# A change to a kernel

A Trainium2 kernel in Tile. Each change is traced through the code before it is run; then its result is given, and at the end why.

## The inputs

From the reference program:

~~~python
D_MODEL = 1024
BATCH = 1
SEQ = 1024
DEPTH = 2
HEAD_DIM = 64
BLOCK = 128
WINDOW = 128
GRID_W = 64
A_HEADS = 6
A_KV_HEADS = 2
B_HEADS = 6
B_KV_HEADS = 2
C_HEADS = 6
C_V_DIM = 2 * HEAD_DIM
X_HEADS = 4
MEM_LEN = 256
REL_HEADS = 6
REL_BUCKETS = 32
REL_MAX_DIST = 128
ROPE_THETA = 10000.0
EPS = 1e-6
NEG_INF = -1e30
N_EVEN = (DEPTH + 1) // 2
N_ODD = DEPTH // 2
EVEN_MIX = (A_HEADS + B_HEADS + X_HEADS) * HEAD_DIM
ODD_MIX = C_HEADS * C_V_DIM + X_HEADS * HEAD_DIM
EVEN_SPLITS = (A_HEADS * HEAD_DIM, A_KV_HEADS * HEAD_DIM, A_KV_HEADS * HEAD_DIM,
               B_HEADS * HEAD_DIM, B_KV_HEADS * HEAD_DIM, B_KV_HEADS * HEAD_DIM,
               X_HEADS * HEAD_DIM, EVEN_MIX)
ODD_SPLITS = (C_HEADS * HEAD_DIM, C_HEADS * HEAD_DIM, C_HEADS * HEAD_DIM, C_HEADS * HEAD_DIM,
              C_HEADS * C_V_DIM, X_HEADS * HEAD_DIM, ODD_MIX)
EVEN_IN = sum(EVEN_SPLITS)
ODD_IN = sum(ODD_SPLITS)
kernel_name = "hybrid_window_axial_diff_encoder"
def setup_inputs(seed: int = 0) -> dict:
    key = jax.random.key(seed)
    ks = jax.random.split(key, 21)
    f32 = jnp.float32
    nrm = lambda k, shape, s: jax.random.normal(k, shape, f32) * s
    gain = lambda k, shape: 1.0 + 0.02 * jax.random.normal(k, shape, f32)
    dinv = D_MODEL ** -0.5
    return {
        "x": nrm(ks[0], (BATCH, SEQ, D_MODEL), 1.0),
        "mem": nrm(ks[1], (BATCH, MEM_LEN, D_MODEL), 1.0),
        "rel_bias": nrm(ks[2], (REL_BUCKETS, REL_HEADS), 0.5),
        "mem_norm": gain(ks[3], (D_MODEL,)),
        "final_norm": gain(ks[4], (D_MODEL,)),
        "even_norm": gain(ks[5], (N_EVEN, D_MODEL)),
        "even_w_in": nrm(ks[6], (N_EVEN, D_MODEL, EVEN_IN), dinv),
        "even_sink": nrm(ks[7], (N_EVEN, A_HEADS), 1.0),
        "even_q_norm": gain(ks[8], (N_EVEN, HEAD_DIM)),
        "even_k_norm": gain(ks[9], (N_EVEN, HEAD_DIM)),
        "even_w_mem_kv": nrm(ks[10], (N_EVEN, D_MODEL, 2 * X_HEADS * HEAD_DIM), dinv),
        "even_w_out": nrm(ks[11], (N_EVEN, EVEN_MIX, D_MODEL), EVEN_MIX ** -0.5),
        "odd_norm": gain(ks[12], (N_ODD, D_MODEL)),
        "odd_w_in": nrm(ks[13], (N_ODD, D_MODEL, ODD_IN), dinv),
        "odd_lambda_q1": nrm(ks[14], (N_ODD, HEAD_DIM), 0.1),
        "odd_lambda_k1": nrm(ks[15], (N_ODD, HEAD_DIM), 0.1),
        "odd_lambda_q2": nrm(ks[16], (N_ODD, HEAD_DIM), 0.1),
        "odd_lambda_k2": nrm(ks[17], (N_ODD, HEAD_DIM), 0.1),
        "odd_subln": gain(ks[18], (N_ODD, C_V_DIM)),
        "odd_w_mem_kv": nrm(ks[19], (N_ODD, D_MODEL, 2 * X_HEADS * HEAD_DIM), dinv),
        "odd_w_out": nrm(ks[20], (N_ODD, ODD_MIX, D_MODEL), ODD_MIX ** -0.5),
    }
def setup_inputs(seed=0):
    import zlib
    import numpy as np
    out = dict(_drawn_inputs(seed))
    spreads = {}
    factors = {'mem_norm': 8.0,
     'final_norm': 23.778,
     'even_norm': 8.0,
     'even_sink': 8.0,
     'even_q_norm': 8.0,
     'even_k_norm': 8.0,
     'odd_norm': 4.071,
     'odd_lambda_q1': 200.0,
     'odd_subln': 200.0}
    for name, (base, spread) in spreads.items():
        noise = np.random.default_rng([zlib.crc32(name.encode()), seed]).standard_normal(out[name].shape)
        drawn = base * np.exp(spread * noise) if base else spread * noise
        out[name] = __import__('jax').numpy.asarray(drawn.astype(out[name].dtype))
    for name, factor in factors.items():
        out[name] = (out[name] * factor).astype(out[name].dtype)
    return out
~~~

## The kernel

This version passes the check below. Parts that the changes do not touch are left out, as marked.

~~~python
import math
from collections import deque
from contextlib import ExitStack, nullcontext
import numpy as np
import concourse.bass as bass
import concourse.tile as tile
from concourse import mybir
from concourse.masks import make_identity
from concourse._compat import with_exitstack
F32 = mybir.dt.float32
F32R = mybir.dt.float32r
AF = mybir.ActivationFunctionType
ALU = mybir.AluOpType
AX = mybir.AxisListType
P = 128
S = 1024
D = 1024
KT = 8
TT = 8
MEM = 256
# ... lines 21 to 24 left out
XPOS = (0, 2, 1, 3)
# ... lines 26 to 30 left out
NB0 = 1
# ... lines 32 to 35 left out
XB = 0
# ... lines 37 to 54 left out
        self.tiles = tiles
# ... lines 56 to 65 left out
        self.tiles = tiles
# ... lines 67 to 70 left out
class Jobs:
    def __init__(self, jobs, load):
        self.jobs = jobs
# ... lines 74 to 113 left out
    def ensure(self, *tags):
        for t in tags:
            while t not in self.done:
                if not self._advance():
                    if t in self.done:
                        break
                    raise RuntimeError("job %s is held back at step %d" % (t, self.step))
# ... lines 121 to 125 left out
def encoder_kernel(ctx, tc, A):
# ... lines 127 to 129 left out
    def pool(stack, name, side="left", space=None):
        kw = {} if space is None else {"space": space}
        return stack.enter_context(
            tc.tile_pool(name=name, bufs=1, side=side, reuse_waits="tile", **kw))
    const = pool(ctx, "const")
    wp = pool(ctx, "wp")
    sm = pool(ctx, "sm")
    ps = pool(ctx, "ps", space=PSUM)
    dr = pool(ctx, "dr", space=DRAM)
    def dma(out, in_, eng=None):
        if out.dtype == F32R and in_.dtype == F32R:
            out, in_ = out.bitcast(F32), in_.bitcast(F32)
        (eng or nc.sync).dma_start(out=out, in_=in_)
# ... lines 143 to 161 left out
        return ps.tile([P, 1024], F32, tag="S", name=name, bufs=2)
    def ps_t(name):
        return ps.tile([P, 512], F32, tag="T", name=name, bufs=2)
    def ps_a(name):
        return ps.tile([P, 512], F32, tag="A", name=name, bufs=2)
    def stat(name, n=1, bufs=3):
        return sm.tile([P, n], F32, tag=name, name=name, bufs=bufs)
# ... lines 169 to 171 left out
    def load_w(src, after=None, fast=False):
        his, los = [], []
        for kh in range(2):
            raw = wp.tile([P, 4, P], F32, tag="wr", name="wr", bufs=2)
            dma(raw, src[:, 4 * kh:4 * kh + 4, :])
            hi = wp.tile([P, 4, P], F32R, tag="wh", name="wh", bufs=4)
# ... lines 178 to 192 left out
        tag, bufs = (("wr", 2), ("wh", 4), ("wl", 4))[(0, 1, 2, 1, 2)[i % 5] if nh else 0]
        raw = wp.tile([P, 512], F32, tag=tag, name="wor", bufs=bufs)
        dma(raw, w_out[l][KORD[l][k], :, nh * 512:(nh + 1) * 512])
        hi, lo = (t[:, k, :] for t in wtile[nh])
# ... lines 197 to 204 left out
    wout, wtile, half = {}, [], [False]
    def half_done():
        half[0] = True
# ... lines 208 to 210 left out
    def proj_job(w, hT, ntok, consume):
        return proj_jobs([w], hT, ntok, [consume])
    def proj_jobs(ws, hT, ntok, consumes, on_half=None):
        hh, hl = hT
        pend = []
        for c0, wi in ((c0, wi) for c0 in range(0, ntok, 512) for wi in range(len(ws))):
# ... lines 217 to 237 left out
    def split_to(hi, lo, src, scale=None):
        if scale is None:
            nc.scalar.copy(hi, src)
            return nc.vector.tensor_tensor(out=lo, in0=src, in1=hi, op=ALU.subtract)
        else:
            nc.scalar.activation(hi, src, AF.Identity, scale=scale)
            return nc.vector.scalar_tensor_tensor(out=lo, in0=src, scalar=scale, in1=hi,
                                           op0=ALU.mult, op1=ALU.subtract)
    def norm_tile(xt, junk):
        ss = stat("ss")
        nc.scalar.activation(junk, xt, AF.Square, accum_out=ss)
        v = stat("v")
        nc.vector.tensor_scalar(out=v, in0=ss, scalar1=1.0 / D, scalar2=EPS, op0=ALU.mult, op1=ALU.add)
        r = stat("r")
# ... lines 252 to 254 left out
    def scale_tile(xt, r, slow=False):
        if slow:
            return nc.gpsimd.tensor_tensor(out=xt, in0=xt, in1=r.to_broadcast([P, D]), op=ALU.mult)
        return nc.vector.tensor_scalar(out=xt, in0=xt, scalar1=r, scalar2=None, op0=ALU.mult)
    def transpose_tile(xt, hT, t):
        hh, hl = hT
        for j in range(2):
# ... lines 262 to 265 left out
            o = slice(t * P, (t + 1) * P)
            Tv = T.rearrange("p (k c) -> p k c", k=4)
            split_to(hh[:, 4 * j:4 * j + 4, o], hl[:, 4 * j:4 * j + 4, o], Tv)
    def bcast_row(pl, row, tag, bufs=1):
        t = pl.tile([P, D], F32, tag=tag, name=tag, bufs=bufs)
        dma(t, row.partition_broadcast(P))
        return t
    class Main:
        pass
    def open_main(stack, side, l):
# ... lines 276 to 282 stand in the diff
        return M.pl.tile([P, 512], dt, tag="sg", name=name, bufs=M.cfg["sg"])
    def new_q(M, name):
        n, b = M.cfg["Q"]
        return M.pl.tile([P, n], F32R, tag="Q", name=name, bufs=b)
    def new_k(M, name):
        return M.pl.tile([P, 1024], F32R, tag="K", name=name, bufs=M.cfg["K"])
    def new_kl(M, name):
        return M.pl.tile([P, 1024], F32R, tag="KL", name=name, bufs=M.cfg["KL"])
    def new_v(M, name):
        return M.pl.tile([P, 8, 2, P], F32R, tag="V", name=name, bufs=M.cfg["V"])
    def q_rows(dst, dc, hi, lo, src_half, hi_half, n=512):
        s = slice(src_half * 64, src_half * 64 + 64)
        a = slice(hi_half * 64, hi_half * 64 + 64)
        b = slice(64 - hi_half * 64, 128 - hi_half * 64)
        dma(dst[a, dc:dc + n], hi[s, :n])
        dma(dst[b, dc:dc + n], lo[s, :n])
    def k_rows(dst, dc, hi, src_half, n=512):
        s = slice(src_half * 64, src_half * 64 + 64)
        dma(dst[0:64, dc:dc + n], hi[s, :n])
        dma(dst[64:128, dc:dc + n], hi[s, :n])
    def v_consume(M, c0, n, acc, put):
        raw = sg(M, "vraw", F32)[:, :n]
        nc.scalar.copy(raw, acc)
        def d():
            T = ps_t("tv")
            for i in range(n // P):
                nc.tensor.transpose(T[:, i * P:(i + 1) * P], raw[:, i * P:(i + 1) * P], ident)
            put(c0 // P, n // P, T)
        return [d]
    def put_v_kv(V):
        def put(t0, nt, T):
            Tv = T.rearrange("p (t kv d) -> p t kv d", t=4, kv=2)
            hi, lo = V[:, t0:t0 + nt, :, 0:64], V[:, t0:t0 + nt, :, 64:128]
            split_to(hi, lo, Tv[:, :nt])
        return put
    def put_v_full(V):
        def put(t0, nt, T):
            Tv = T.rearrange("p (t d) -> p t d", t=4)
            split_to(V[:, t0:t0 + nt, 0, :], V[:, t0:t0 + nt, 1, :], Tv[:, :nt])
        return put
    def gate_consume(gt):
        def c(c0, n, acc):
            g = gt[:, c0:c0 + n]
            nc.scalar.activation(g, acc, AF.Tanh, scale=0.5)
            nc.vector.scalar_tensor_tensor(out=g, in0=g, scalar=1.0, in1=acc, op0=ALU.add, op1=ALU.mult)
            return []
        return c
    def new_gate(M):
        return M.pl.tile([P, S], F32, tag="gy", name="gy", bufs=M.cfg["gy"])
    def y_evac(M, acc, gt, hr, c0, n=256):
        a = slice(hr * 64, hr * 64 + 64)
        b = slice(64 - hr * 64, 128 - hr * 64)
# ... lines 335 to 338 left out
    def run_steps(steps, jobs, hooks=None):
# ... lines 340 to 342 left out
        for i in range(n + LAG + 1):
# ... lines 344 to 347 left out
            if i < n:
                if steps[i].need:
                    jobs.ensure(*steps[i].need)
                steps[i].s1()
            if p3 < n and p3 + steps[p3].lag + 1 <= i:
                st, p3 = steps[p3], p3 + 1
                if st.s3 is not None:
                    if st.need3:
                        jobs.ensure(*st.need3)
# ... lines 357 to 360 left out
            if jobs is not None:
                jobs.pull(f - f // 2)
# ... lines 363 to 369 left out
            if jobs is not None:
                jobs.pull(f // 2)
# ... lines 372 to 375 left out
                    posts.remove(q)
    class Step:
        need = ()
        need3 = ()
# ... lines 380 to 389 stand in the diff
            return M.at.tile([P, 1024], F32, tag="e", name="e", bufs=M.ebufs)
        return M.xpool.tile([P, 1024], F32, tag="ex", name="e", bufs=M.xbufs)
    def new_pt(M):
        h, lo = (Halves([M.at.tile([P, 4, 256], F32R, tag="PT%s%d" % (c, j), name="PT" + c, bufs=1)
                         for j in range(2)]) for c in "hl")
        return h, lo
    def dense_s2(M, e, st):
        def f():
            if st.sub == 0:
                st.grp["pt"] = new_pt(M)
            h, lo = st.grp["pt"]
            for j in range(2):
# ... lines 402 to 406 left out
                o = slice(st.sub * P, st.sub * P + P)
                split_to(h[:, 4 * j:4 * j + 4, o], lo[:, 4 * j:4 * j + 4, o], Tv)
        return f
# ... lines 410 to 420 stand in the diff
            def put(t0, nt, T):
                Tv = T.rearrange("p (t h d) -> p t h d", t=4, h=2)[:, :2]
                o = X["v"][:, :, 2 * p:2 * p + 2, :]
                split_to(o[:, :, :, 0:64], o[:, :, :, 64:128], Tv)
            return lambda c0, n, acc: v_consume(M, c0, n, acc, put)
        return [("m%d" % i, w_mem[l][i],
                 lambda w, i=i: proj_job(w, memT, MEM, (mk_consume if i < 2 else mv_consume)(i % 2)))
                for i in range(4)]
    def x_steps(M, X, gates, fill, qtile, ydst):
        steps = []
        for qb in range(8):
            st = Step()
            st.sub = qb % 2
            if st.sub == 0:
                grp = {}
            st.grp = grp
            e = [None]
            st.fill = fill
# ... lines 439 to 452 stand in the diff
                ev = et.rearrange("p (h m) -> p h m", h=4)
                z = stat("z4", 4)
                for h in range(4):
                    nc.scalar.activation(ev[:, h, :], Sp[:, h, :], AF.Exp, bias=mn[:, h:h + 1],
                                         scale=-1.0, accum_out=z[:, h:h + 1])
                rz = stat("rz4", 4)
# ... lines 459 to 465 left out
            if st.sub == 1:
                def s3(qb=qb, grp=grp):
                    v = X["v"]
                    ph, pl_ = grp["pt"]
                    for p in range(2):
                        acc = ps_a("ox")
                        t = M.at.tile([P, 256], F32, tag="yt", name="yt", bufs=2)
                        for j in range(2):
                            h = 2 * p + j
                            n = 0
                            for kt in range(2):
                                for pt in (ph, pl_):
                                    nc.tensor.matmul(acc[:, j * 256:j * 256 + 256], v[:, kt, h, :],
                                                     pt[:, 2 * XPOS[h] + kt, :], start=(n == 0), stop=(n == 3))
                                    n += 1
                        for j in range(2):
                            a = slice(j * 64, j * 64 + 64)
# ... lines 483 to 496 left out
    def y_chunk(l, t, ks):
        ysv = ysc[l].rearrange("m p (t c) -> t p m c", c=P)
        out = {}
        for kh in range(2):
            for a, b in ((0, EARLY[l]), (EARLY[l], 8)):
# ... lines 502 to 504 left out
                if (kh, 0) not in out:
                    out[kh, 0] = (wp.tile([P, 4, P], F32, tag="wr", name="yr", bufs=2),
                                  wp.tile([P, 4, P], F32R, tag="wh", name="yh", bufs=4),
# ... lines 508 to 514 left out
    def y_mm(acc, ch, nh, k, start, stop, cols=slice(0, 512)):
        yh, yl = ch[k]
        wh, wl = (w[:, cols] for w in wout[nh * 8 + k])
# ... lines 518 to 524 left out
    def pre_job(l, t, src):
        rows = slice(t * P, (t + 1) * P)
        def run(ch):
            pend = []
            i = 0
            for nh in range(2):
# ... lines 531 to 539 left out
                nc.vector.tensor_tensor(out=xh, in0=acc, in1=xh, op=ALU.add)
                dma(xpsc[l][rows, cols], xh)
        return dict(tag="pre%d" % t, run=run, load=lambda: y_chunk(l, t, range(EARLY[l])),
                    when=lambda: len(wout) == 16 and all((l, m) in stored for m in range(EARLY[l])))
    left = ExitStack()
    right = ExitStack()
    ctx.callback(left.close)
    ctx.callback(right.close)
    r1 = pool(left, "r1", "left")
    hT = hh, hl = new_hT(r1)
    M = open_main(right, "right", 0)
    att = ExitStack()
    M.at = pool(att, "att0", "right")
    M.ebufs = 3
    top_stack = ExitStack()
    top = pool(top_stack, "top", "right")
    cosT = top.tile([P, S], F32, name="cosT")
    sinT = top.tile([P, S], F32, name="sinT")
    small = const.tile([P, N_SMALL], F32, name="small")
    dma(small, A["small"])
    sinkb = small[:, C_SINK:C_SINK + 6]
    gsub = small[:, C_SUB:C_SUB + 1]
    blk2 = small[:, C_BLK:C_BLK + 2]
    xts = []
    for t in range(TT):
        xt = M.pl.tile([P, D], F32, tag=("Q", "K")[t // 4], name="xt", bufs=4)
# ... lines 566 to 572 stand in the diff
            last[0] = (scale_tile(xts[t], r, t in SLOW), pw[0])
    def x_half(th):
        ts = range(4 * th, 4 * th + 4)
        banks = [ps_a("txa"), ps_a("txa")] if th == 0 else []
# ... lines 577 to 580 left out
        for k0 in range(0, KT, nb):
# ... lines 582 to 585 left out
            ks = range(k0, min(KT, k0 + nb))
            for i, t in enumerate(ts):
                for k in ks:
                    nc.tensor.transpose(banks[k - k0][:, i * P:(i + 1) * P], xts[t][:, k * P:(k + 1) * P], ident)
            for k in ks:
                c = slice(th * 512, th * 512 + 512)
                split_to(hh[:, k, c], hl[:, k, c], banks[k - k0], small[:, C_GE + k:C_GE + k + 1])
    last = [None]
    def job(jobs, tag, src, run, after=-1):
        jobs.append(dict(tag=tag, src=src, run=run, after=after))
    ld = lambda j: load_w(j["src"], fast=j["tag"] in FAST)
    def rope_job(p, dst):
        gcol = gq if p is not None else small[:, C_KN:C_KN + 1]
        def consume(c0, n, acc):
            qg, rot = (top.tile([P, 512], F32, tag=n_, name=n_, bufs=1) for n_ in ("qg", "rot"))
            sq = sg(M, "sq", F32)
# ... lines 602 to 609 left out
            def d1():
# ... lines 611 to 616 left out
                nc.vector.tensor_scalar(out=v, in0=T[:, 0:8], scalar1=1.0 / 64, scalar2=EPS,
                                        op0=ALU.mult, op1=ALU.add)
                nc.vector.tensor_tensor(out=qg, in0=qg, in1=rot, op=ALU.add)
                if p is not None:
                    t0 = c0 // P
# ... lines 622 to 625 left out
                    dst(c0, qg)
                    return
                r = stat("r8", 8, 2)
                rstd_from(r, v, 8)
                R = st["R"] = sg(M, "rr", F32)
                nc.scalar.copy(R.rearrange("p (t d h) -> p t h d", t=4, h=2),
                               r.rearrange("p (t h) -> p t h", h=2).unsqueeze(3).to_broadcast([P, 4, 2, 64]))
            def d2():
# ... lines 634 to 638 left out
                dst(c0, rot)
            return [d1, d2] if p is None else [d1]
        return consume
    Bq = [None] * 6
    B = {}
    Aq = [None] * 6
    Ak = {}
    Xq = [None] * 4
    gates = {}
# ... lines 648 to 661 stand in the diff
            split_to(hi, lo, f)
            c = slice(c0, c0 + 512)
            for h in range(2):
                g = 2 * p + h
                a = 64 * (g // 3)
                dma(bq_d[g][a:a + 64, c], hi[h::2, :])
                dma(bq_d[g][64 - a:128 - a, c], lo[h::2, :])
        return f_
    def load_q(store, src, h):
        store[h] = new_q(M, "q")
        dma(store[h], src[h])
    def aq_consume(p):
        def c(c0, n, acc):
            hi, lo = sg(M), sg(M)
            split_to(hi, lo, acc, -0.125)
            for h in range(2):
                q_rows(aq_d[2 * p + h], c0, hi, lo, h, (2 * p + h) // 3)
            return []
        return c
    def q_consume(Qs, p, hi_half):
        def c(c0, n, acc):
            hi, lo = sg(M), sg(M)
            split_to(hi, lo, acc, -0.125)
            for h in range(2):
                g = 2 * p + h
                if Qs[g] is None:
                    Qs[g] = new_q(M, "q")
                q_rows(Qs[g], c0, hi, lo, h, hi_half(g))
            return []
        return c
# ... lines 692 to 707 stand in the diff
    def gate_job(m):
        def run(w):
            gates[m] = new_gate(M)
            yield from proj_job(w, hT, S, gate_consume(gates[m]))
        return run
    X = {}
    jl = []
    NX = 8
    seq = [("B", h, qb) for h in range(NB0) for qb in range(8)]
    bs = [("B", h, qb) for h in range(NB0, 6) for qb in range(8)]
    as_ = [("A", h, p) for h in range(6) for p in range(4)]
    for c in PAT:
        seq.append((as_ if c == "A" else bs).pop(0))
    def last_step(kind, h):
        return max(i for i, x in enumerate(seq) if x[:2] == (kind, h))
    def add(l, jl, tag, run, after=-1):
        job(jl, tag, w_in[l][TIDX[l][tag]], run, after)
    def aq(p, after):
        add(0, jl, "aq%d" % p, lambda w: proj_job(w, hT, S, aq_consume(p)), after)
    def bq(p, after):
        add(0, jl, "bq%d" % p, lambda w: proj_job(w, hT, S, rope_job(p, bq_dst(p))), after)
    def gt(l, m, after=-1):
        add(l, jl, "g%d" % m, gate_job(m), after)
    jl.append(dict(tag="xq0", load=lambda: [load_w(w_in[0][TIDX[0]["xq%d" % p]], [i.ins for i in last[0]]) for p in range(2)],
                   run=lambda ws: proj_jobs(ws, hT, S, [q_consume(Xq, p, lambda g: g % 2) for p in range(2)])))
    memT = mem_h, mem_l = new_pt(M)
    for tag, src, run in mem_jobs(M, 0, memT, X):
        job(jl, tag, src, run)
    for m in (0, 1, 3, 4, 6, 7):
        gt(0, m, {3: 1, 0: NX, 4: NX + 2, 1: NX + 4}.get(m, -1))
    def last_gates(w):
        for m in (5, 2):
            gates[m] = new_gate(M)
        return proj_jobs([w, load_w(w_in[0][TIDX[0]["g2"]])], hT, S, [gate_consume(gates[m]) for m in (5, 2)],
                         half_done)
    add(0, jl, "g5", last_gates, NX + max(last_step("B", 1), last_step("A", 1)) + 2)
# ... lines 744 to 751 stand in the diff
    jl.sort(key=lambda j: JORD.index(j["tag"]))
    for t in PRE[0]:
        jl.append(pre_job(0, t, x_d))
    jobs = Jobs(jl, ld)
# ... lines 756 to 764 left out
    jobs.step = 0
    jobs._load(0)
    jobs.step = -1
# ... lines 768 to 772 left out
    for t in range(2):
        dma(memt[:, t, :], A["mem"][0, t * P:(t + 1) * P, :])
    for t in range(2):
        r = norm_tile(memt[:, t, :], new_e(M))
        scale_tile(memt[:, t, :], r, True)
    for k in range(KT):
        if k % 2 == 0:
            T = ps_t("tm")
        Tk = T[:, (k % 2) * 256:(k % 2) * 256 + 256]
        for t in range(2):
# ... lines 783 to 790 stand in the diff
    for i in range(2):
        for j in range(2):
            dma(memT_d[i][:, 4 * j:4 * j + 4, :], memT[i].tiles[j])
    tab = const.tile([32, 6], F32, name="tab")
    dma(tab, A["rel_bias"])
    nc.vector.tensor_scalar(out=tab, in0=tab, scalar1=-1.0, scalar2=None, op0=ALU.mult)
    oh = sg(M, "oh", F32)[:32, :]
    dma(oh, A["onehot"])
    vp = ps_t("vp")
    nc.tensor.matmul(vp[0:6, :], tab, oh, start=True, stop=True)
    vs = sg(M, "vs", F32)[:6, :]
    nc.vector.tensor_copy(vs, vp[0:6, :])
    dma(vec_d, vs)
    dma(skew_d, bass.AP(vec_d.tensor, vec_d.offset, [[512, 6], [0, P], [1, 512]]))
    far = const.tile([P, 2, 6], F32, name="far")
    nc.vector.tensor_scalar(out=far, in0=small[:, C_FAR:C_FAR + 12].rearrange("p (a b) -> p a b", a=2), scalar1=-1.0, scalar2=None, op0=ALU.mult)
    lp = sg(M, "lp", F32)[:, :128].rearrange("p (a b) -> p a b", a=2)
    lamt = sg(M, "lamt", F32)[:, :256].rearrange("p (a b) -> p a b", a=4)
    dma(lamt, A["lam"])
    nc.vector.tensor_tensor(out=lp, in0=lamt[:, 0::2, :], in1=lamt[:, 1::2, :], op=ALU.mult)
    ls = const.tile([P, 2], F32, name="ls")
    nc.vector.tensor_reduce(out=ls, in_=lp, op=ALU.add, axis=AX.X)
# ... lines 813 to 815 left out
    nc.vector.tensor_scalar(out=nlam, in0=le[:, 1:2], scalar1=le[:, 0:1], scalar2=-LAM_INIT,
                            op0=ALU.subtract, op1=ALU.add)
    gs = const.tile([P, 1], F32, name="gs")
    nc.vector.tensor_scalar(out=gs, in0=gsub, scalar1=1.0 - LAM_INIT, scalar2=None, op0=ALU.mult)
    jobs.ensure("m1")
    def skew_src(h):
        return bass.AP(skew_d.tensor, skew_d.offset + h * P * 512 + 127, [[511, P], [1, 384]])
    steps = x_steps(M, X, gates, 3, lambda h, qb: (Xq[h], qb * P), 0)
# ... lines 824 to 827 left out
    def x7():
        last_x()
        jobs.ensure("bq0")
        load_q(Bq, bq_d, 0)
    steps[7].s1 = x7
    bgrp = {}
    if True:
        def b_step(h, qb):
# ... lines 836 to 840 left out
            grp = st.grp = bgrp["g"]
            e = [None]
            def s1(h=h, qb=qb, e=e):
                if qb == 2 and h < 5:
# ... lines 845 to 856 stand in the diff
                et = new_e(M)
                z = stat("z")
                mr = stat("mr")
                nc.vector.tensor_tensor(out=mr, in0=mn, in1=rq[:, qb, h:h + 1], op=ALU.mult)
                nc.scalar.activation(et, Sp, AF.Exp, bias=mr, scale=nrq[:, qb, h:h + 1], accum_out=z)
                rz = stat("rz")
# ... lines 863 to 867 left out
            if st.sub == 1:
                def s3(h=h, qb=qb, grp=grp):
                    ph, pl_ = grp["pt"]
                    acc = ps_a("ob")[:, :256]
                    n = 0
                    for kt in range(8):
                        for pt in (ph, pl_):
                            nc.tensor.matmul(acc, B["v"][:, kt, h // 3, :], pt[:, kt, :],
# ... lines 876 to 878 left out
                    if h % 2 == 1 and qb == 7:
                        store_y(0, KORD[0].index(3 + h // 2), gates[3 + h // 2])
                st.s3 = s3
                st.need3 = ("bv", "g%d" % (3 + h // 2))
# ... lines 883 to 896 stand in the diff
        nc.gpsimd.tensor_tensor(out=t, in0=t, in1=mask, op=ALU.add)
        abias[h] = t
    if True:
        def a_step(h, p):
            st = Step()
            st.fill = 1
            grp = {}
            e = [None]
            def s1(h=h, p=p, e=e):
                if p == 1 and h < 5:
                    a_bias(h + 1)
                if p == 3 and h < 5:
                    jobs.ensure("aq%d" % ((h + 1) // 2))
                    load_q(Aq, aq_d, h + 1)
                Sp = ps_s("sa").rearrange("p (j c) -> p j c", j=2)
                et = new_e(M)[:, :768].rearrange("p (j c) -> p j c", j=2)
                mn = stat("mn2", 2)
                z = stat("z2", 2)
                for j in range(2):
                    qb = 2 * p + j
# ... lines 917 to 923 stand in the diff
                                                   accum_out=mn[:, j:j + 1])
                    nc.scalar.activation(et[:, j, c:c + n], et[:, j, c:c + n], AF.Exp,
                                         bias=mn[:, j:j + 1], scale=-1.0, accum_out=z[:, j:j + 1])
                es = stat("es", 2)
                nc.scalar.activation(es, mn, AF.Exp, bias=sinkb[:, h:h + 1], scale=1.0)
                nc.vector.tensor_tensor(out=z, in0=z, in1=es, op=ALU.add)
                rz = stat("rz2", 2)
# ... lines 931 to 939 left out
            def s2(p=p, e=e, grp=grp):
                ph, pl_ = grp["pt"] = [M.at.tile([P, 4, 256], F32R, tag="PT%s%d" % (c, p % 2), name="PTa", bufs=1)
                                       for c in "hl"]
                for j in range(2):
# ... lines 944 to 949 left out
                    o = slice(j * P, j * P + P)
                    split_to(ph[:, j + r0:j + r1_, o], pl_[:, j + r0:j + r1_, o], Tv)
            st.s2 = s2
            def s3(h=h, p=p, grp=grp):
# ... lines 954 to 981 left out
    jobs.drain()
# ... lines 983 to 985 left out
    def out_proj(l, hT_next, stack):
# ... lines 987 to 990 left out
        src = x_d if l == 0 else x1sc
# ... lines 992 to 1005 left out
        def mm(ps_, ch, ks, first):
            for acc, c, n in ps_:
                for k in ks:
                    for _ in y_mm(acc, ch, c // 512, k, k == first, k == 7, slice(c % 512, c % 512 + n)):
# ... lines 1010 to 1022 left out
        for i, t in enumerate(order):
# ... lines 1024 to 1028 left out
                xrs.append(xres(order[i + 2]))
            if pend is not None:
                transpose_tile(pend[0], hT_next, pend[1])
                pend = None
# ... lines 1033 to 1039 stand in the diff
                nc.vector.tensor_tensor(out=x1[:, h], in0=acc, in1=xr[:, h], op=ALU.add)
                nc.scalar.activation((xr if tail else xs)[:, h], x1[:, h], AF.Square, accum_out=ss[:, j:j + 1])
                if tail:
                    nc.vector.tensor_tensor(out=xs[:, h], in0=x1[:, h], in1=gb[:, h], op=ALU.mult)
                if l == 0:
                    dma(x1sc[rows, h], x1[:, h])
            for j in range(1, len(eps)):
                nc.vector.tensor_tensor(out=ss[:, 0:1], in0=ss[:, 0:1], in1=ss[:, j:j + 1], op=ALU.add)
            v = stat("v")
            nc.vector.tensor_scalar(out=v, in0=ss[:, 0:1], scalar1=1.0 / D, scalar2=EPS, op0=ALU.mult, op1=ALU.add)
            r = stat("r")
            rstd_from(r, v, 1)
            if tail:
# ... lines 1053 to 1055 left out
                for h in (slice(512, 1024), slice(0, 512)):
                    dma(out_d[rows, h], xs[:, h])
            else:
                for _, c, n in eps:
                    h = slice(c, c + n)
                    nc.vector.scalar_tensor_tensor(out=xs[:, h], in0=x1[:, h], scalar=r, in1=gb[:, h],
                                                   op0=ALU.mult, op1=ALU.mult)
                    if l == 1:
                        dma(out_d[rows, h], xs[:, h])
            if l == 0:
                pend = (xs, t)
        if pend is not None:
            transpose_tile(pend[0], hT_next, pend[1])
    r2 = pool(right, "r2", "right")
# ... lines 1070 to 1076 left out
    half[0] = False
    hT = hT1
    M = open_main(left, "left", 1)
    M.at = M.pl
    M.ebufs = 4
    jl = []
    C = [dict() for _ in range(6)]
    gates = {}
    Xq1 = {}
    def ck_job(h):
        def run(w):
            C[h]["k"] = [new_k(M, "ck0"), new_k(M, "ck1")]
            C[h]["kl"] = new_kl(M, "ckl")
            def c(c0, n, acc):
                hi = sg(M)
                nc.scalar.copy(hi, acc)
                nc.vector.tensor_tensor(out=C[h]["kl"][:, c0:c0 + 512], in0=acc, in1=hi, op=ALU.subtract)
                for m in range(2):
                    k_rows(C[h]["k"][m], c0, hi, m)
                return []
            yield from proj_job(w, hT, S, c)
        return run
    def half_q(store, p, hi_half):
        def c(c0, n, acc):
            hi, lo = sg(M), sg(M)
            split_to(hi, lo, acc, -0.125)
            for m in range(2):
                q = new_q(M, "cq")
                store[(2 * p + m, c0 // 512)] = q
                q_rows(q, 0, hi, lo, m, hi_half(m))
            return []
        return c
    X = {}
    memT = new_pt(M)
    for i in range(2):
# ... lines 1112 to 1118 stand in the diff
    for tag, src, run in mem_jobs(M, 1, memT, X):
        job(jl, tag, src, run)
    gt(1, 6)
    gt(1, 7)
    for h in range(6):
        a = -1 if h == 0 else 8 + 8 * (h - 1)
        add(1, jl, "k%d" % h, ck_job(h), a)
        add(1, jl, "q%d" % h, lambda w, h=h: proj_job(w, hT, S, half_q(C[h], 0, lambda m: m)),
            8 if h == 0 else a + 4)
        if h < 5:
            add(1, jl, "v%d" % h, v_job(C[h], True), 9 if h == 0 else 8 + 8 * (h - 1) + 1)
            gt(1, h, 9 if h == 0 else a + 2)
    def last_vg(w):
        C[5]["v"] = new_v(M, "v")
        gates[5] = new_gate(M)
        put = put_v_full(C[5]["v"])
        return proj_jobs([w, load_w(w_in[1][TIDX[1]["g5"]])], hT, S,
                         [lambda c0, n, acc: v_consume(M, c0, n, acc, put), gate_consume(gates[5])], half_done)
    add(1, jl, "v5", last_vg, 8 + 8 * 4 + 2)
    jl[-1]["also"] = ("g5",)
    for t in PRE[1]:
        jl.append(pre_job(1, t, x1sc))
    jobs = Jobs(jl, ld)
    toeps = {}
    def load_toep(h):
        t = M.pl.tile([P, TOEP], F32, tag="toep", name="toep", bufs=2)
        dma(t[:, 768:1152], skew_src(h))
# ... lines 1146 to 1149 left out
    jobs.ensure("m1")
    steps = x_steps(M, X, gates, 3, lambda h, qb: (Xq1[(h, qb // 4)], (qb % 4) * P), 1)
# ... lines 1152 to 1154 left out
    for h in range(6):
        for qb in range(8):
# ... lines 1157 to 1159 left out
            if st.sub == 0:
                grp = {"z": None}
            st.grp = grp
            e = [None]
            def s1(h=h, qb=qb, e=e, grp=grp):
# ... lines 1165 to 1171 stand in the diff
                Sps = [ps_s("sc"), ps_s("sc")]
                qc = slice((qb % 4) * P, (qb % 4) * P + P)
                for m in range(2):
                    for j in range(2):
                        c = slice(j * 512, (j + 1) * 512)
                        nc.tensor.matmul(Sps[m][:, c], C[h][(m, qb // 4)][:, qc], C[h]["k"][m][:, c],
                                         start=True, stop=False)
                for j in range(2):
                    for m in range(2):
                        c = slice(j * 512, (j + 1) * 512)
                        r = slice(m * 64, m * 64 + 64)
                        nc.tensor.matmul(Sps[m][:, c], C[h][(m, qb // 4)][r, qc], C[h]["kl"][r, c],
                                         start=False, stop=True)
                for m in range(2):
                    Sp = Sps[m]
                    et = new_e(M)
                    w0 = 896 - P * qb
                    nc.vector.tensor_tensor_reduce(out=et, in0=Sp, in1=toeps[h][:, w0:w0 + 1024], scale=1.0,
                                                   scalar=BIG, op0=ALU.add, op1=ALU.min,
                                                   accum_out=mn[:, m:m + 1])
                    nc.scalar.activation(et, et, AF.Exp, bias=mn[:, m:m + 1], scale=-1.0,
                                         accum_out=z[:, m:m + 1])
# ... lines 1194 to 1200 stand in the diff
                                               op0=ALU.mult, op1=ALU.add)
                e[0] = es[0]
            st.s1 = s1
            st.s2 = dense_s2(M, e, st)
            if st.sub == 1:
                def s3(h=h, qb=qb, grp=grp):
                    ph, pl_ = grp["pt"]
                    V = C[h]["v"]
                    acc = ps_a("oc")[:, :256]
                    n = 0
                    for kt in range(8):
                        for v, pt in ((0, ph), (0, pl_), (1, ph)):
                            nc.tensor.matmul(acc, V[:, kt, v, :], pt[:, kt, :], start=(n == 0), stop=(n == 23))
                            n += 1
                    O = M.pl.tile([P, 256], F32, tag="O", name="O", bufs=2)
# ... lines 1216 to 1222 stand in the diff
                    st_ = {}
                    def d1():
                        T = ps_t("ssqc")
# ... lines 1226 to 1235 stand in the diff
                        T = ps_t("rbcc")
                        for i in range(2):
                            nc.tensor.transpose(T[:, i * P:(i + 1) * P],
                                                st_["r"][:, i:i + 1].to_broadcast([P, P]), ident)
# ... lines 1240 to 1250 left out
    def hooks1(i):
        wout_hook(1, jobs, "g5", r2)
    run_steps(steps, jobs, hooks1)
    jobs.drain()
    left.close()
    st1 = ExitStack()
    out_proj(1, None, st1)
    st1.close()
    right.close()
# ... lines 1260 to 1283 left out
def _constants():
# ... lines 1285 to 1303 left out
    mask = np.where(np.abs(r) <= 128, 0.0, 1e30).astype(np.float32)
    return dict(cosT=cosT, sinT=sinT, onehot=onehot, mask=mask)
# ... lines 1306 to 1318 left out
~~~

## The check

Each version is built for the chip and then run in the instruction-level simulator with its race detector on. The run must end, and the outputs must be finite and agree with the reference within bounds. A version can fail by a data race, a semaphore race, a deadlock, NaN or inf, wrong values, a read of memory that it has not written, or a refusal by the build. The simulator fills memory that was never written with NaN and refuses most reads of bytes that still belong to an earlier tile. Tile gives a tile its slot at its first write; tiles of one tag take their slots in the order in which the code first writes them, while other ready work may be reordered; a deadlock over slots is found when the kernel is built.

## Change 1, to the kernel above

~~~diff
--- before.py
+++ after.py
@@ -276,7 +276,7 @@
         M = Main()
         M.ne, M.xbufs = 0, 0
         M.pl = pool(stack, "main%d" % l, side)
-        M.cfg = (dict(Q=(1024, 4), K=4, KL=2, V=2, gy=4, sg=3) if l == 0
+        M.cfg = (dict(Q=(1024, 4), K=4, KL=4, V=1, gy=4, sg=3) if l == 0
                  else dict(Q=(512, 6), K=4, KL=2, V=2, gy=2, sg=3))
         return M
     def sg(M, name="sg", dt=F32R):
@@ -380,10 +380,9 @@
         lag = 2
         s3 = None
         fill = 0
-    def qk(ps_ap, qt, qc, kh, kl, kvh, ks, n):
-        r = slice(kvh * 64, kvh * 64 + 64)
-        nc.tensor.matmul(ps_ap, qt[:, qc:qc + P], kh[:, ks:ks + n], start=True, stop=False)
-        nc.tensor.matmul(ps_ap, qt[r, qc:qc + P], kl[r, ks:ks + n], start=False, stop=True)
+    def qk(ps_ap, qt, qc, kh, kl, ks, n):
+        for i, k in enumerate((kh, kl)):
+            nc.tensor.matmul(ps_ap, qt[:, qc:qc + P], k[:, ks:ks + n], start=(i == 0), stop=(i == 1))
     def new_e(M):
         M.ne = (M.ne + 1) % (M.ebufs + M.xbufs)
         if M.ne < M.ebufs:
@@ -410,11 +409,11 @@
     def mem_jobs(M, l, memT, X):
         def mk_consume(p):
             def c(c0, n, acc):
-                hi = sg(M)
-                nc.scalar.copy(hi[:, :n], acc)
-                nc.vector.tensor_tensor(out=X["kl"][:, p, :], in0=acc, in1=hi[:, :n], op=ALU.subtract)
+                hi, lo = sg(M), sg(M)
+                split_to(hi[:, :n], lo[:, :n], acc)
                 for h in range(2):
                     k_rows(X["kh"][:, 2 * p + h, :], 0, hi, h, n)
+                    k_rows(X["kl"][:, 2 * p + h, :], 0, lo, h, n)
                 return []
             return c
         def mv_consume(p):
@@ -439,14 +438,9 @@
             def s1(qb=qb, e=e):
                 kh, kl = X["kh"], X["kl"]
                 Sp = ps_s("sx").rearrange("p (h m) -> p h m", h=4)
-                for h0 in (0, 2):
-                    for h in (h0, h0 + 1):
-                        qt, qc = qtile(h, qb)
-                        nc.tensor.matmul(Sp[:, XPOS[h], :], qt[:, qc:qc + P], kh[:, h, :], start=True, stop=False)
-                    for h in (h0, h0 + 1):
-                        qt, qc = qtile(h, qb)
-                        r = slice((h % 2) * 64, (h % 2) * 64 + 64)
-                        nc.tensor.matmul(Sp[:, XPOS[h], :], qt[r, qc:qc + P], kl[r, h // 2, :], start=False, stop=True)
+                for h in range(4):
+                    qt, qc = qtile(h, qb)
+                    qk(Sp[:, XPOS[h], :], qt, qc, kh[:, h, :], kl[:, h, :], 0, MEM)
                 mn = stat("mn4", 4)
                 nc.vector.tensor_reduce(out=mn, in_=Sp, op=ALU.min, axis=AX.X)
                 et = new_e(M)
@@ -566,7 +560,7 @@
         xts.append(xt)
     def load_x(t):
         dma(xts[t], x_d[t * P:(t + 1) * P, :])
-    memt = M.pl.tile([P, 2, D], F32, tag="V", name="memt", bufs=2)
+    memt = M.pl.tile([P, 2, D], F32, tag="V", name="memt", bufs=M.cfg["V"])
     def x_norm(th):
         for t in range(4 * th, 4 * th + 4):
             r = norm_tile(xts[t], new_e(M))
@@ -648,14 +642,14 @@
     def bk_dst(c0, f):
         if "k" not in B:
             B["k"] = [new_k(M, "bk0"), new_k(M, "bk1")]
-            B["kl"] = new_kl(M, "bkl")
+            B["kl"] = [new_kl(M, "bkl0"), new_kl(M, "bkl1")]
         hi, lo = sg(M), sg(M)
         split_to(hi, lo, f)
         c = slice(c0, c0 + 512)
         for h in range(2):
-            dma(B["k"][h][0:64, c], hi[h::2, :])
-            dma(B["k"][h][64:128, c], hi[h::2, :])
-            dma(B["kl"][64 * h:64 * h + 64, c], lo[h::2, :])
+            for k, src in ((B["k"][h], hi), (B["kl"][h], lo)):
+                dma(k[0:64, c], src[h::2, :])
+                dma(k[64:128, c], src[h::2, :])
     def bq_dst(p):
         def f_(c0, f):
             hi, lo = sg(M), sg(M)
@@ -692,16 +686,16 @@
     def ak_consume(c0, n, acc):
         if "k" not in Ak:
             Ak["k"] = [new_k(M, "ak0"), new_k(M, "ak1")]
-            Ak["kl"] = new_kl(M, "akl")
-        hi = sg(M)
-        nc.scalar.copy(hi, acc)
-        nc.vector.tensor_tensor(out=Ak["kl"][:, c0:c0 + 512], in0=acc, in1=hi, op=ALU.subtract)
+            Ak["kl"] = [new_kl(M, "akl0"), new_kl(M, "akl1")]
+        hi, lo = sg(M), sg(M)
+        split_to(hi, lo, acc)
         for h in range(2):
             k_rows(Ak["k"][h], c0, hi, h)
+            k_rows(Ak["kl"][h], c0, lo, h)
         return []
-    def v_job(store, full):
+    def v_job(store, full, pl=None):
         def run(w):
-            store["v"] = new_v(M, "v")
+            store["v"] = new_v(M, "v") if pl is None else pl().tile([P, 8, 2, P], F32R, name="av")
             put = (put_v_full if full else put_v_kv)(store["v"])
             yield from proj_job(w, hT, S, lambda c0, n, acc: v_consume(M, c0, n, acc, put))
         return run
@@ -744,8 +738,8 @@
     jl[-1]["also"] = ("g2",)
     add(0, jl, "bk", lambda w: proj_job(w, hT, S, rope_job(None, bk_dst)))
     add(0, jl, "bv", v_job(B, False))
-    add(0, jl, "ak", lambda w: proj_job(w, hT, S, ak_consume), NX)
-    add(0, jl, "av", v_job(Ak, False), NX)
+    add(0, jl, "ak", lambda w: proj_job(w, hT, S, ak_consume), NX + 3)
+    add(0, jl, "av", v_job(Ak, False, lambda: abias["pool"]), NX + 8 * NB0)
     for p in range(3):
         bq(p, -1)
         aq(p, NX)
@@ -783,8 +777,8 @@
             nc.tensor.transpose(Tk[:, t * P:(t + 1) * P], memt[:, t, k * P:(k + 1) * P], ident)
         split_to(mem_h[:, k, :], mem_l[:, k, :], Tk, small[:, C_GM + k:C_GM + k + 1])
     X["kh"] = M.pl.tile([P, 4, MEM], F32R, tag="K", name="xkh", bufs=4)
-    X["kl"] = M.pl.tile([P, 2, MEM], F32R, tag="KL", name="xkl", bufs=2)
-    X["v"] = M.pl.tile([P, 2, 4, P], F32R, tag="V", name="xv", bufs=2)
+    X["kl"] = M.pl.tile([P, 4, MEM], F32R, tag="KL", name="xkl", bufs=M.cfg["KL"])
+    X["v"] = M.pl.tile([P, 2, 4, P], F32R, tag="KL", name="xv", bufs=M.cfg["KL"])
     dma(cosT, A["cosT"])
     dma(sinT, A["sinT"])
     jobs.ensure("xq0")
@@ -845,12 +839,14 @@
                     jobs.ensure("bq%d" % ((h + 1) // 2))
                     load_q(Bq, bq_d, h + 1)
                 if h == NB0 and qb == 0:
-                    jobs.ensure("aq0", "bq2")
+                    jobs.ensure("bq2")
+                    open_ab()
+                    jobs.ensure("aq0")
                     load_q(Aq, aq_d, 0)
                     a_bias(0)
                 Sp = ps_s("sb")
                 for j in range(2):
-                    qk(Sp[:, j * 512:(j + 1) * 512], Bq[h], qb * P, B["k"][h // 3], B["kl"], h // 3,
+                    qk(Sp[:, j * 512:(j + 1) * 512], Bq[h], qb * P, B["k"][h // 3], B["kl"][h // 3],
                        j * 512, 512)
                 mn = stat("mn")
                 nc.vector.tensor_reduce(out=mn, in_=Sp, op=ALU.min, axis=AX.X)
@@ -883,14 +879,14 @@
             st.need = ("bk", "bq%d" % (h // 2))
             return st
     abias = {}
+    def open_ab():
+        top_stack.close()
+        ab = pool(top_stack, "ab", "right")
+        mask = ab.tile([P, 384], F32, name="mask")
+        dma(mask, A["mask"])
+        abias["mask"], abias["pool"] = mask, ab
+        M.xpool, M.xbufs = ab, XB
     def a_bias(h):
-        if "mask" not in abias:
-            top_stack.close()
-            ab = pool(top_stack, "ab", "right")
-            mask = ab.tile([P, 384], F32, name="mask")
-            dma(mask, A["mask"])
-            abias["mask"], abias["pool"] = mask, ab
-            M.xpool, M.xbufs = ab, XB
         mask = abias["mask"]
         t = abias["pool"].tile([P, 384], F32, tag="ab", name="ab", bufs=2)
         dma(t, skew_src(h))
@@ -917,7 +913,7 @@
                     lo, hi = max(0, qb - 1) * P, min(8, qb + 2) * P
                     c = lo - (qb - 1) * P
                     n = hi - lo
-                    qk(Sp[:, j, c:c + n], Aq[h], qb * P, Ak["k"][h // 3], Ak["kl"], h // 3, lo, n)
+                    qk(Sp[:, j, c:c + n], Aq[h], qb * P, Ak["k"][h // 3], Ak["kl"][h // 3], lo, n)
                     nc.vector.tensor_tensor_reduce(out=et[:, j, c:c + n], in0=Sp[:, j, c:c + n],
                                                    in1=abias[h][:, c:c + n], scale=1.0,
                                                    scalar=nsink[:, h:h + 1], op0=ALU.add, op1=ALU.min,
@@ -1033,7 +1029,7 @@
             rows = slice(t * P, (t + 1) * P)
             x1 = op.tile([P, D], F32, tag="x1", name="x1", bufs=2)
             xs = op.tile([P, D], F32, tag="xs", name="xs", bufs=2)
-            ss = stat("ssn", 4)
+            ss = stat("z4", 4)
             tail = l == 1 and i == TT - 1
             for j, (acc, c, n) in enumerate(eps):
                 h = slice(c, c + n)
@@ -1112,7 +1108,7 @@
         for j in range(2):
             dma(memT[i].tiles[j], memT_d[i][:, 4 * j:4 * j + 4, :])
     X["kh"] = M.pl.tile([P, 4, MEM], F32R, tag="K", name="xkh1", bufs=M.cfg["K"])
-    X["kl"] = M.pl.tile([P, 2, MEM], F32R, tag="KL", name="xkl1", bufs=M.cfg["KL"])
+    X["kl"] = M.pl.tile([P, 4, MEM], F32R, tag="KL", name="xkl1", bufs=M.cfg["KL"])
     X["v"] = M.pl.tile([P, 2, 4, P], F32R, tag="V", name="xv1", bufs=M.cfg["V"])
     for p in range(2):
         add(1, jl, "xq%d" % p, lambda w, p=p: proj_job(w, hT, S, half_q(Xq1, p, lambda m: m)))
@@ -1165,7 +1161,7 @@
                 if qb == 1 and h < 5:
                     load_toep(h + 1)
                 if qb % 2 == 0:
-                    grp["z"] = stat("cz", 4, 3)
+                    grp["z"] = stat("mn", 4, 3)
                 z = grp["z"][:, 2 * (qb % 2):2 * (qb % 2) + 2]
                 mn = stat("mn2", 2)
                 es = []
@@ -1194,7 +1190,7 @@
                     es.append(et)
                 rz = stat("rz")
                 nc.vector.reciprocal(rz, z[:, 1:2])
-                c = stat("cc")
+                c = stat("mr")
                 nc.vector.scalar_tensor_tensor(out=c, in0=z[:, 0:1], scalar=nlam, in1=rz,
                                                op0=ALU.mult, op1=ALU.mult)
                 nc.vector.scalar_tensor_tensor(out=es[0], in0=es[1], scalar=c, in1=es[0],
@@ -1216,7 +1212,7 @@
                     nc.scalar.copy(O, acc)
                     sq = M.pl.tile([P, 256], F32, tag="sq", name="sqc", bufs=2)
                     nc.scalar.activation(sq, acc, AF.Square)
-                    z2 = stat("z2c", 2)
+                    z2 = stat("es", 2)
                     zv = grp["z"].rearrange("p (t m) -> p t m", m=2)[:, :, 0]
                     nc.vector.scalar_tensor_tensor(out=z2, in0=zv, scalar=EPS, in1=zv,
                                                    op0=ALU.mult, op1=ALU.mult)
@@ -1226,10 +1222,10 @@
                         for i in range(2):
                             nc.tensor.matmul(T[:, 2 * i:2 * i + 2], sq[:, i * P:(i + 1) * P], ones2,
                                              start=True, stop=True)
-                        v = stat("vc", 2)
+                        v = stat("z2", 2)
                         nc.vector.scalar_tensor_tensor(out=v, in0=T[:, 0:4:2], scalar=1.0 / 128, in1=z2,
                                                        op0=ALU.mult, op1=ALU.add)
-                        r = stat("rc", 2)
+                        r = stat("rz2", 2)
                         rstd_from(r, v, 2)
                         st_["r"] = r
                     def d2():
~~~

### Trace

1. Hunks in order.
 - `open_main`: layer 0 tag KL 2→4, tag V 2→1.
 - `qk`: loses `kvh`; both matmuls run over all 128 rows.
 - `mem_jobs`: low keys go through `sg` and `k_rows` into four heads of `X["kl"]`.
 - `x_steps`: four heads in sequence through `qk`.
 - `memt`: `bufs=M.cfg["V"]`.
 - `bk_dst`, `ak_consume`: `kl` becomes a list of two tiles, each with the rows doubled.
 - `v_job`: optional pool, tile "av".
 - `ak` after 11, `av` after 16.
 - `X["kl"]` is `[P,4,MEM]`; layer 0 `X["v"]` moves to tag KL.
 - `b_step`: `ensure("bq2")`, `open_ab()`, `ensure("aq0")`; the new `open_ab` is the former head of `a_bias`.
 - `a_step`: new `qk` call.
 - Stat tags: ssn→z4, cz→mn, cc→mr, z2c→es, vc→z2, rc→rz2.
 - Layer 1 `xkl1`: `[P,4,MEM]`.

2. Arithmetic of the scores. `q_rows` puts q-hi in one half `a` and q-lo in the other half `b`. `k_rows(X["kl"][:, 2 * p + h, :], 0, lo, h, n)` writes lo to rows 0:64 and 64:128. The second matmul therefore gives (q-hi + q-lo)·k-lo; the old one gave q-hi·k-lo. The added term is the true q-lo·k-lo, so the result moves closer to the product. It does not matter which half holds q-hi, since k is the same in both. Signs and scale stay in q (`-0.125`).

3. Do all producers fill both halves of every kl tile?
 - Memory: p = 0,1 and h = 0,1 give heads 0..3, with n = 256 columns each.
 - `bk_dst`: for each h the inner loop over `(B["k"][h], hi), (B["kl"][h], lo)` writes rows 0:64 and 64:128 from `src[h::2, :]`, 64 partitions each, for c0 = 0 and 512.
 - `ak_consume`: `k_rows(Ak["kl"][h], c0, lo, h)` with default n = 512, c0 = 0 and 512.
 - Layer 1 memory uses the same `mk_consume`, and its tile now also has four heads. Its own `ckl` code, which reads `C[h]["kl"][r, c]`, keeps the old layout and is untouched.
 Every byte read has a writer.

4. Consumers. `B["kl"][h // 3]` for h = 0..5 gives index 0 or 1, and likewise `Ak["kl"][h // 3]`. The A step takes `lo, n` as `ks, n`: p = 0, j = 0 gives lo = 0, n = 256; a middle block gives n = 384; the last gives lo = 768, n = 256. All lie inside 1024 columns. Every printed caller of `qk` has the new argument count.

5. PSUM groups in `x_steps`. XPOS = (0,2,1,3) puts heads 0 and 2 in the first 2 KiB bank and heads 1 and 3 in the second. Does the start of head 2 destroy head 0? By the Trainium skill's PSUM page, `first_mm` clears the bank's written bits but not its data, and only a later non-first matmul onto the cleared columns would overwrite. Head 0's two matmuls are both issued before head 2's start, so no open group is cut. In the B step each 512-column half is its own bank.

6. `sg` slots. `mk_consume` now holds hi and lo, two of three slots. Both are written by `split_to` and read by DMAs issued in the same call, so each slot's release depends only on work already issued. `ak_consume` does the same, which is the pattern of `aq_consume`. No cycle forms.

7. Tag KL in layer 0: slot size is 1024 × 4 = 4096 bytes. `xkl` is 4·256·4 = 4096 and `xv` is 2·4·128·4 = 4096, so both fit. First writes take xkl, xv, bkl0, bkl1 in some job order: four tiles, four slots. Then akl0 and akl1 need two releases. bkl0 and bkl1 live through the B steps, so the releases must come from xkl and xv. xkl is last read in s1 of x step 7. xv is read in `s3` of x step 7, which with default `lag = 2` is issued at i = 7+2+1 = 10. `ak` may start only at `NX + 3` = 11, after that read is in the code. If that were earlier, the write would stand ahead of the reader in the code and could deadlock; the raised gate avoids it.

8. Tag V in layer 0 with one slot: memt is 2·1024·4 = 8192, a V tile is 8·2·128·4 = 8192. The order is memt, then bv. memt's last readers are the `tm` transposes, printed before `jobs.ensure("xq0")`. `bv` follows from a job, so the slot is released by earlier work. `av` no longer uses V, and xv has left it. Layer 1 keeps V = 2.

9. Where does `av` get its pool? `abias["pool"]` exists only after `open_ab`, called in B(1,0), whose global index is NX + 8·NB0 = 16 if PAT starts with B; `a_bias(0)` and the first `load_q(Aq...)` were already in that step. `av` is gated to 16, so pulls in steps up to 15 cannot run it. Within step 16, `ensure("bq2")` comes first; if JORD listed av ahead of bq2, the lambda would raise KeyError. JORD is left out. The split of the old `ensure("aq0", "bq2")` is needed only when av stands between bq2 and aq0, or near that, and such an order works: pool opened, then av and aq0 run. Nothing printed contradicts it.

10. Does closing `top` at that point lose live data? `cosT`, `sinT`, `qg` and `rot` are used by rope jobs bk and bq0..2. bk is a need of every B step and bq2 is ensured just before. If bq1 follows bq2 it could use a closed pool; the old `a_bias` closed `top` after the same ensure of bq2 but also after aq0, so an order with bq1 between the two is not excluded by the old version passing, and JORD is unseen.

11. Gates that hold back. `ensure` raises only if a needed tag is held itself or stands behind a held one. At i = 8, bk and bq0 are needed with ak gated to 11; at i = 12, `need3` asks for bv and g3. ak before bk in JORD would raise now, while the old gate of 8 allowed it where bq0 stood ahead of ak. JORD is unseen; the natural order has bk first.

12. Space. In main0, KL +2·4096 and V −8192 sum to zero. The right stack: `top` held 4096·2 + 2048·2 = 12288; `ab` now holds mask 1536 + 2·1536 + av 8192 = 12800, with XB = 0. Growth is 512 bytes at that level. Six stat tags disappear at three buffers each, 18 slots; at 32 bytes a slot that is 576 bytes, more than 512. The widened tag ("mn" at 16 bytes) stays within a 32-byte slot under that same padding. The total is not printed, but the change nets to no growth under that padding.

13. Stat renames and lifetimes. In layer 1 "mn" is taken once per pair with three buffers, exactly as cz was; the step itself uses "mn2", a different tag. "es", "z2" and "rz2" served only A steps, and are taken at three buffers as z2c, vc and rc were. "mr" replaces cc one for one. "z4" serves x steps and `out_proj`, which do not overlap in code order: x steps of layer 0, out_proj 0, x steps of layer 1, out_proj 1. No new tile lives across more allocations than before.

14. Operands: matmul inputs stay float32r in SBUF, with outputs of at most one bank. The low split reads one PSUM input on VectorE. The `xv` view keeps shape `[P,2,4,P]`, as read by `v[:, kt, h, :]`.

15. Weighing. No certain fault appears. The riskiest new access is the akl1 write into xv's former slot, closed by `NX + 3` against lag 2; next is `av` in the `ab` pool, closed by the gate at 16 plus the split ensure, subject to the unseen JORD. Space rests on the 512 against 576 balance. The forecast is that the version passes; if not, a build-time stop over slots or space is likeliest.

Verdict before the run: it passes the check (chance of passing: 79 in 100).

### Result

The version deadlocked.

~~~text
DeadlockException: Deadlock detected!
Tile toep_8629 (needed by I-8631, InstTensorCopy from kernel.py::1143) is waiting for a slot of tag 'toep' (without tag= or offset=, a tile's tag is its name) of pool 'main1' (bufs=2); all of that tag's slots are held by toep_6724, toep_7796.
Tile cq_6898 (needed by I-6899, InstDMACopy from kernel.py::142) is waiting for a slot of tag 'Q' of pool 'main1' (bufs=6); all of that tag's slots are held by cq_6781, cq_6784, cq_6816, cq_6819, cq_6863, cq_6866.
Tile sg_6942 (needed by I-6944, InstTensorTensor from kernel.py::241) is waiting for a slot of tag 'sg' (without tag= or offset=, a tile's tag is its name) of pool 'main1' (bufs=3); all of that tag's slots are held by sg_6894, sg_6895, sg_6941.
Tile acc_7014 (needed by I-7015, InstMatmult from kernel.py::227) is waiting for a slot of tag 'A' of pool 'ps' (bufs=2); all of that tag's slots are held by acc_6916, acc_6965.
Tile sx_7158 (needed by I-7159, InstMatmult from kernel.py::385) is waiting for a slot of tag 'S' of pool 'ps' (bufs=2); all of that tag's slots are held by sx_7023, sx_7069.
Tile wr_7136 (needed by I-7137, InstDMACopy from kernel.py::142) is waiting for a slot of tag 'wr' (without tag= or offset=, a tile's tag is its name) of pool 'wp' (bufs=2); all of that tag's slots are held by wr_7092, wr_7098.
Tile wh_7094 (needed by I-7096, InstTensorCopy from kernel.py::180) is waiting for a slot of tag 'wh' (without tag= or offset=, a tile's tag is its name) of pool 'wp' (bufs=4); all of that tag's slots are held by wh_6955, wh_6961, wh_7004, wh_7010.
If the tiles on a line above must be live at the same time, raise bufs= for their tag or give some of them another tag.
  line 1311, in kernel: with tile.TileContext(nc) as tc:
~~~

## Trying a fix

Step 6 missed a cycle. Layer 1's `half_q` writes eight `cq` tiles through `xq0` and `xq1`; tag Q has six slots. `cq_6898` therefore waits for an x step to finish with an early query, and its sources `sg_6894` and `sg_6895` stay held. The next job, `m0`, takes `sg_6941` for its high part; its low part, `sg_6942`, needed by the subtraction at line 241, finds all three `sg` slots taken. The x steps need `X["kl"]`, filled from that tile, so Q is never released. The added `lo` in `hi, lo = sg(M), sg(M)` of `mk_consume` set this off: before, one slot sufficed. The repair must stage both parts in one slot. Each has 256 columns and an `sg` tile has 512, so no extra memory is needed, unlike more `sg` or Q slots.

~~~diff
--- before.py
+++ after.py
@@ -410,6 +410,7 @@
         def mk_consume(p):
             def c(c0, n, acc):
-                hi, lo = sg(M), sg(M)
-                split_to(hi[:, :n], lo[:, :n], acc)
+                hl_ = sg(M)
+                hi, lo = hl_[:, 0:n], hl_[:, n:2 * n]
+                split_to(hi, lo, acc)
                 for h in range(2):
                     k_rows(X["kh"][:, 2 * p + h, :], 0, hi, h, n)
~~~

The memory-key jobs again need one `sg` slot, the third one, while two stay with the blocked query half. Their copies finish without Q, so the x steps can run and release it. The two halves occupy columns 0:256 and 256:512, disjoint and exactly filling the tile, and `k_rows` reads only the first n columns of each view. Space is unchanged. The remaining risk is a fault in space or in later layer 1 slots that this deadlock hid. Chance of passing: 86 in 100.

The patched version passed the check.

The run confirms that one `sg` slot per memory-key consumer removes the deadlock; the patched version was not run on a chip. The messages name no job, but `sg_6942` is an `sg` tile of pool `main1` written at line 241, the unscaled branch of `split_to`. Of the printed layer 1 consumers only `mk_consume` takes an `sg` tile for that write, and `m0` is its first job after `xq1`. The try's "must" is too strong: filling the memory keys before the `xq` jobs would also break this cycle on paper, though that was not run. The patch cures the fault and keeps the four-head low keys. It gives up separate release of the high and low parts. `ak_consume` still takes two slots, and passes so.

## Why change 1 failed

A job may wait for a slot only if the slot's release does not need output that this job, or work behind it, can produce only once it has the slot. The numbers come from `Q=(512, 6)` and `sg=3` in `M.cfg`, and from `half_q`, which takes a new Q tile for each head and each 512-column half. Before the change the subtraction wrote `X["kl"][:, p, :]` directly, so the consumer needed only the slot that the blocked query pair left free.

On a chip. The build stops while the instructions are being ordered, so no program exists and nothing reaches a chip.

The trace in hindsight. Step 6 went wrong. It said that "each slot's release depends only on work already issued" and that "No cycle forms". It counted two of three `sg` slots for one consumer as if no other job held any. Its remark that `ak_consume` follows the pattern of `aq_consume` is true, but it says nothing of `half_q`, whose DMAs out of `hi` and `lo` wait for Q slots.

The printed code shows the clash: `add(1, jl, "xq%d" % p, ...)` stands before the `mem_jobs` loop, so two slots held plus two wanted is four against three. Layer 0 differs: `q_consume` stores four full-width tiles in `Q=(1024, 4)`, one for each x head.

Step 3 visited the layer 1 use of `mk_consume` but checked only which bytes are written. Step 15 rested on step 6 when it said that "No certain fault appears", and that was false too. It ranked the akl1 slot and the `ab` pool as the riskiest places; the patched version passed with both as they were.

To carry over. When a change adds a scratch tile to a shared consumer, count that tag's slots for every layer that runs it, together with the scratch held by an earlier job that is itself blocked on another tag. Ask whether freeing that other tag needs the new consumer's output.
